# A change to a kernel

A Trainium2 kernel in raw Bass. Each change is traced through the code before it is run; then its result is given, and at the end why.

## The inputs

From the reference program:

~~~python
D_MODEL = 1024
BATCH = 1
SEQ = 512
DEPTH = 1
N_BRANCH = 4
BR_WIDTH = 512
CONV_K = 4
NORM_EPS = 1e-6
GDN_HEADS = 4
GDN_DK = 128
GDN_DV = 128
GDN_CHUNK = 64
GLA_HEADS = 4
GLA_DK = 64
GLA_DV = 128
GLA_LOWRANK = 16
GLA_GATE_NORMALIZER = 16.0
GLA_CHUNK = 64
SSD_HEADS = 8
SSD_HEADDIM = 64
SSD_STATE = 128
SSD_GROUPS = 2
SSD_CHUNK = 64
NSA_HEADS = 8
NSA_KV_HEADS = 2
NSA_HEADDIM = 64
CMP_BLOCK = 32
CMP_STRIDE = 16
SEL_BLOCK = 64
SEL_TOPK = 16
WINDOW = 512
NSA_QBLOCK = 64
FORCED_SCORE = 1e4
GDN_QK = GDN_HEADS * GDN_DK
GDN_V = GDN_HEADS * GDN_DV
GLA_K = GLA_HEADS * GLA_DK
GLA_V = GLA_HEADS * GLA_DV
SSD_INNER = SSD_HEADS * SSD_HEADDIM
SSD_BC = SSD_GROUPS * SSD_STATE
NSA_Q = NSA_HEADS * NSA_HEADDIM
NSA_KV = NSA_KV_HEADS * NSA_HEADDIM
D_IN = sum(w for _, w in IN_SPLITS)
F32 = jnp.float32
_first_inputs = first_inputs
_narrow_inputs = first_inputs
N_MEM = 256
ATTN_HEADS = 8
ATTN_HEAD_DIM = D_MODEL // 16
RET_HEADS = 4
RET_QK_DIM = D_MODEL // 16
def setup_inputs(seed=0):
    out = dict(first_inputs(seed))
    for name, value in second_inputs(seed + 1).items():
        if name != "x":
            out[name + "_2"] = value
    return out
def setup_inputs(seed=0):
    import zlib
    import numpy as np
    out = dict(_drawn_inputs(seed))
    spreads = {}
    factors = {'mem_2': 6.192,
     'norm_mix_w_2': 8.0,
     'attn_q_norm_w_2': 8.0,
     'attn_k_norm_w_2': 8.0,
     'ret_decay_f_2': 47.648,
     'ret_decay_b_2': 47.968,
     'ret_gn_w_2': 8.0,
     'norm_mem_w_2': 8.0,
     'norm_memkv_w_2': 8.0,
     'w_mq_2': 7.453,
     'w_mkv_2': 5.737,
     'mem_q_norm_w_2': 8.0,
     'mem_k_norm_w_2': 8.0,
     'w_mo_2': 5.932,
     'norm_moe_w_2': 8.0,
     'w_group_2': 3.023,
     'w_router_2': 2.929,
     'w_exp_gate_2': 2.768}
    for name, (base, spread) in spreads.items():
        noise = np.random.default_rng([zlib.crc32(name.encode()), seed]).standard_normal(out[name].shape)
        drawn = base * np.exp(spread * noise) if base else spread * noise
        out[name] = jnp.asarray(drawn.astype(out[name].dtype))
    for name, factor in factors.items():
        out[name] = (out[name] * factor).astype(out[name].dtype)
    return out
~~~

## The kernel

This version passes the check below. Parts that the changes do not touch are left out, as marked.

~~~python
import math
from contextlib import ExitStack
import numpy as np
import concourse.bass as bass
from concourse import mybir
F32 = mybir.dt.float32
I32 = mybir.dt.int32
U32 = mybir.dt.uint32
ALU = mybir.AluOpType
ACT = mybir.ActivationFunctionType
AX = mybir.AxisListType
P = 128
D = 1024
KD = D // P
SEQ = 512
NT = SEQ // P
# ... lines 17 to 34 left out
N_EXPERTS = 32
N_GROUPS = 4
FF = 512
SLOTS = 64
N_OVER = -(-((2 * SEQ - N_EXPERTS) // SLOTS) // 2) * 2
N_BLOCKS = N_EXPERTS + N_OVER
N_CMP = 31
SLOPES = [2.0 ** (-8.0 * (h + 1) / ALIBI_HEADS) for h in range(ALIBI_HEADS)]
BAND = SEQ + (NT - 1) * P
def shape_constants():
# ... lines 45 to 58 left out
    same = (p // 64) == (c // 64)
# ... lines 60 to 70 left out
    count = (a <= 64) * 1.0 + ((a % 4 == 0) & (a <= 256)) + (a % 16 == 0)
    t["mix_dist"] = -a
    t["mix_log"] = np.where(count > 0, np.log(np.maximum(count, 1)), MASKED)
    t["ahead"] = np.maximum(-dist, 0)
    t["ahead"] = np.maximum((band - (NT - 1) * P) - p, 0)
# ... lines 76 to 82 left out
    at = 0
    cols = []
    for k, v in t.items():
# ... lines 86 to 88 left out
        cols.append(v)
# ... lines 90 to 92 left out
        self.sem, self.n, self.base = sem, 0, 0
    def up(self, by=1):
        self.n += by
        return self.sem, by
    def at(self, k):
        return self.sem, self.base + k
    def now(self):
        return self.sem, self.n
class Core:
# ... lines 102 to 110 stand in the diff
        self.achain = n("scalar_step")
        self.gchain = n("gpsimd_step")
        self.ready = n("product_ready")
# ... lines 114 to 126 stand in the diff
    def ps(self, stack, name, shape=(P, SEQ), dt=F32):
# ... lines 128 to 134 stand in the diff
        at, n = self.const_at[name]
        return self.ins["shape_constants"][:, at:at + n]
def linker(eng, sig):
    def link(ins):
        ins.then_inc(*sig.up())
        eng.wait_ge(*sig.now())
        return ins
    return link
class Stream:
    def __init__(self, core, stack, slots, items):
# ... lines 145 to 151 stand in the diff
        _, _, a, b = self.items[n]
        return self.ring[:, n % self.slots, 0:a * b].rearrange("p (a b) -> p a b", a=a)
    def load(self, sp):
        n = self.issued
        key, src, _, _ = self.items[n]
        sp.dma_start(self.view(key), src).then_inc(*self.landed[n % self.slots].up(16))
        self.issued += 1
    def arrived(self, eng, key):
        n = self.at[key]
        eng.wait_ge(self.landed[n % self.slots].sem, 16 * (n // self.slots + 1))
    def refill(self, sp, key, wait=None):
        assert self.at[key] + self.slots == self.issued or self.issued >= len(self.items), key
        if self.issued < len(self.items):
            if wait:
                sp.wait_ge(*wait)
            self.load(sp)
def product_block(core, jobs, stream=None, loads=(), banks=6):
    nc = core.nc
    st = ExitStack()
    bank = [core.ps(st, f"bank{b}") for b in range(banks)]
# ... lines 172 to 174 left out
    for job in jobs:
        seen[job[2]] += 1
        nth.append(seen[job[2]])
    last_of = {}
    for j, job in enumerate(jobs):
        if job[0] is not None:
            last_of[job[0]] = j
    with core.block() as block:
        @block.sync
        def _(sp):
            for dst, src in loads:
                sp.dma_start(dst, src).then_inc(*core.dma.up(16))
            for key in sorted(last_of, key=lambda k: last_of[k]):
                stream.refill(sp, key, core.ready.at(last_of[key] + 1))
# ... lines 189 to 200 left out
        def reader(eng, which, chain):
            link = linker(eng, chain)
            if loads:
                eng.wait_ge(*core.dma.at(16 * len(loads)))
            for j, (_, _, e, read) in enumerate(jobs):
                if e == which:
                    eng.wait_ge(*core.ready.at(j + 1))
                    read(link, bank[j % banks]).then_inc(*free[which].up())
        @block.vector
        def _(dve):
            reader(dve, "v", core.vchain)
        @block.scalar
        def _(act):
            reader(act, "a", core.achain)
    st.close()
def sum_of(nc, out, pairs):
    for n, (lhsT, rhs) in enumerate(pairs):
        last = nc.tensor.matmul(out, lhsT, rhs, start=(n == 0), stop=(n == len(pairs) - 1))
    return last
def copy_on(nc, which, out, in_):
    return nc.vector.tensor_copy(out, in_) if which == "v" else nc.scalar.copy(out, in_)
def transpose_job(core, srcs, dst, which, gain=None, item=None):
# ... lines 223 to 225 left out
    def fill(bank):
        for i, s in enumerate(srcs):
            last = nc.tensor.transpose(bank[0:n, i * m:(i + 1) * m], s, core.ident[0:m, 0:m])
# ... lines 229 to 239 left out
def channel_major(core, stream, src, item, cols, m, ntok=SEQ, kd=KD):
# ... lines 241 to 245 left out
def token_major(core, stream, src, item, tile, cols, n, kd=KD):
# ... lines 247 to 251 left out
def rms_rows(core, src, tiles, dst):
# ... lines 253 to 259 left out
    with core.block() as block:
        @block.scalar
        def _(act):
            link = linker(act, core.achain)
            for t in range(tiles):
                link(nc.scalar.activation(sq[:], src[:, t, :], ACT.Square, accum_out=ss[:, t:t + 1]))
            nc.scalar.activation(rs[:], ss[:], ACT.Sqrt, scale=1.0 / D, bias=core.eps[:, 0:1]).then_inc(*rooted.up())
# ... lines 267 to 274 left out
def norm_to_channels(core, src, tiles, gain, hT, keep=None):
    st = ExitStack()
    xn = keep if keep is not None else core.sb(st, "normed", [P, tiles, D])
# ... lines 278 to 283 left out
def norm_channels(core, chunks, group, eps, gains, per_head, ntok=SEQ, mean=True):
# ... lines 285 to 291 left out
    bank = [core.ps(st, f"sums{b}") for b in range(2)]
# ... lines 293 to 337 left out
    bank = [core.ps(st, f"raw{b}") for b in range(4)]
# ... lines 339 to 344 left out
        def _(sp):
            for key in sorted(last_of, key=lambda k: last_of[k]):
                stream.refill(sp, key, core.ready.at(last_of[key] + 1))
# ... lines 348 to 371 left out
        def _(act):
            for j, (_, _, dst, w) in enumerate(chunks):
                act.wait_ge(*convolved.at(j + 1))
                nc.scalar.activation(dst, acc[:, j % 3, :], ACT.Silu,
                                     bias=bias[:, w:w + 1] if bias is not None else 0.0).then_inc(*activated.up())
    st.close()
def merge_branch(core, stream, hT, yT, n, merged):
# ... lines 379 to 382 left out
    gate = core.sb(st, "gate", [P, 3, SEQ])
    part = core.sb(st, "part", [P, 3, SEQ])
    gated, multiplied, added = core.sig("gate_ready"), core.sig("branch_gated"), core.sig("branch_added")
    jobs = [(half, t) for half in range(2) for t in range(NT)]
    w_br = stream.view(f"w_br{n}")
    with core.block() as block:
        @block.sync
        def _(sp):
            stream.refill(sp, f"merge{n}_0", core.ready.at(NT))
            stream.refill(sp, f"merge{n}_1", core.ready.at(2 * NT))
            stream.refill(sp, f"w_br{n}", None)
        @block.tensor
        def _(pe):
            stream.arrived(pe, f"w_br{n}")
            for j, (half, t) in enumerate(jobs):
                stream.arrived(pe, f"merge{n}_{half}")
                if j >= 3:
                    pe.wait_ge(*gated.at(j - 2))
# ... lines 401 to 405 left out
        def _(act):
            for j in range(len(jobs)):
# ... lines 408 to 410 left out
                nc.scalar.activation(gate[:, j % 3, :], gate_bank[j % 3][:], ACT.Sigmoid).then_inc(*gated.up())
        @block.vector
        def _(dve):
            for j, (half, t) in enumerate(jobs):
                dve.wait_ge(*gated.at(j + 1))
# ... lines 416 to 427 left out
def gate_with_z(core, stream, hT, item, y, out=None):
    nc = core.nc
    st = ExitStack()
    bank = [core.ps(st, f"z{b}") for b in range(4)]
    z = core.sb(st, "z", [P, 2, SEQ])
    gated, used = core.sig("z_ready"), core.sig("z_used")
    with core.block() as block:
        @block.sync
        def _(sp):
            stream.refill(sp, item, core.ready.at(NT))
        @block.tensor
        def _(pe):
            stream.arrived(pe, item)
            for t in range(NT):
                token_major(core, stream, hT, item, t, 0, SEQ)(bank[t]).then_inc(*core.ready.up())
        @block.scalar
        def _(act):
            for t in range(NT):
# ... lines 446 to 448 left out
                nc.scalar.activation(z[:, t % 2, :], bank[t][:], ACT.Silu).then_inc(*gated.up())
        @block.vector
        def _(dve):
            for t in range(NT):
                dve.wait_ge(*gated.at(t + 1))
                nc.vector.tensor_tensor(y[:, t, :], y[:, t, :], z[:, t % 2, :], ALU.mult).then_inc(*used.up())
# ... lines 455 to 489 left out
        def fill(bank, t=t):
# ... lines 491 to 528 left out
    bank = core.ps(st, "sums")
# ... lines 530 to 534 left out
        def _(pe):
            nc.tensor.matmul(bank[:, 0:n], upto, rate[:].rearrange("p t h -> p (t h)"), start=True, stop=True)
            nc.tensor.matmul(bank[:, n:2 * n], core.ones, rate[:].rearrange("p t h -> p (t h)"), start=True, stop=True
                             ).then_inc(*summed.up())
# ... lines 539 to 546 left out
        def _(act):
            act.wait_ge(*split.at(1))
            nc.scalar.activation(e_rest[:], tot[:], ACT.Exp)
            nc.scalar.activation(e_cum[:], cum[:], ACT.Exp)
            nc.scalar.activation(e_total[:].rearrange("p t h -> p (t h)"), bank[:, n:2 * n], ACT.Exp)
    st.close()
def gdn(core, stream, hT, dec, y):
# ... lines 554 to 561 left out
    inner = ExitStack()
# ... lines 563 to 566 left out
        def _(sp):
            sp.dma_start(taps[:], ins["conv_a"]).then_inc(*core.dma.up(16))
            sp.wait_ge(*core.dma.at(16))
# ... lines 570 to 581 left out
    inner = ExitStack()
    rows = [core.ps(inner, f"rows{b}") for b in range(2)]
# ... lines 584 to 595 left out
        def _(sp):
            sp.dma_start(strict[:], core.const("strict_bias")).then_inc(*core.dma.up(16))
            sp.dma_start(causal[:], core.const("causal_biasT")).then_inc(*core.dma.up(16))
# ... lines 599 to 649 left out
    inner = ExitStack()
# ... lines 651 to 656 left out
    first = [core.ps(psum_in, f"first{b}") for b in range(2)]
# ... lines 658 to 665 left out
        def _(sp):
            for lvl in range(7):
                sp.dma_start(level[:, lvl, :], core.const(f"level{lvl}")).then_inc(*core.dma.up(16))
            sp.wait_ge(*core.dma.at(16 * 7))
        @block.vector
        def _(dve):
            for t in range(NT):
                nc.vector.tensor_copy(four(inv[:, t, :]), core.ident.unsqueeze(1).to_broadcast([P, H, P]))
                nc.vector.tensor_copy(four(invT[:, t, :]), core.ident.unsqueeze(1).to_broadcast([P, H, P]))
# ... lines 675 to 736 left out
    scaled, solved, kept = core.sig("kv_scaled"), core.sig("kv_solved"), core.sig("kv_kept")
# ... lines 738 to 761 left out
        def _(act):
            for t in range(NT):
                act.wait_ge(*solved.at(t + 1))
                nc.scalar.copy(u[:, t, :], u_bank[t % 2][:])
                nc.scalar.copy(wT[:, t, :], w_bank[t % 2][:]).then_inc(*kept.up())
# ... lines 767 to 771 left out
    y_bank = [core.ps(psum_in, f"y{b}") for b in range(2)]
    s_bank = core.ps(psum_in, "ds")
# ... lines 774 to 810 left out
        def _(act):
            for t in range(NT):
                act.wait_ge(*stepped.at(t + 1))
                nc.scalar.copy(y[:, t, :], y_bank[t % 2][:]).then_inc(*written.up())
# ... lines 815 to 817 left out
def gla(core, stream, hT, gkT, y):
    nc, ins = core.nc, core.ins
    st = ExitStack()
    H, DK, DV = 4, 64, 128
# ... lines 822 to 831 left out
        def read(link, bank, t=t):
# ... lines 833 to 839 left out
        jobs.append((None, lambda bank, t=t: nc.tensor.matmul(bank[:, 0:256], gkT[:, t * P:(t + 1) * P], w_gk[:],
                                                              start=True, stop=True), "v",
                     lambda link, bank, t=t: nc.vector.tensor_tensor(gk[:, t, :], bank[:, 0:256], b_gk[:], ALU.add)))
    product_block(core, jobs, stream, loads=[(w_gk[:], ins["w_gk"][0]), (b_gk[:], ins["b_gk"].to_broadcast([P, 256]))]
                  + [(mats[:, i, :], core.const(x)) for i, x in enumerate(names)])
    inner = ExitStack()
# ... lines 846 to 849 left out
        def _(dve):
            link = linker(dve, core.vchain)
            dve.wait_ge(*logged.at(1))
            link(nc.vector.scalar_tensor_tensor(out=gk[:], in0=gk[:], scalar=0.0, in1=mag[:], op0=ALU.min, op1=ALU.subtract))
            nc.vector.tensor_scalar(gk[:], gk[:], 1.0 / 16.0, None, ALU.mult)
        @block.scalar
        def _(act):
            link = linker(act, core.achain)
            link(nc.scalar.activation(mag[:], gk[:], ACT.Abs))
            link(nc.scalar.activation(mag[:], mag[:], ACT.Exp, scale=-1.0))
            nc.scalar.activation(mag[:], mag[:], ACT.Ln, bias=core.one[:, 0:1]).then_inc(*logged.up())
    inner.close()
    inner = ExitStack()
# ... lines 863 to 880 left out
        def _(act):
            act.wait_ge(*summed.at(1))
            nc.scalar.activation(dec[:], tot[0:DK, 0:NT * H], ACT.Exp)
        @block.vector
        def _(dve):
            nc.vector.memset(state[:], 0.0)
    sums = [core.ps(inner, f"sums{b}") for b in range(3)]
# ... lines 888 to 914 left out
        near, far, y_bank, s_bank = (core.ps(psum_in, x) for x in ("near", "far", "y", "ds"))
# ... lines 916 to 951 left out
            def _(act):
                act.wait_ge(*stepped.at(1))
                nc.scalar.copy(y[:, t, :], y_bank[:])
# ... lines 955 to 957 left out
def ssd(core, stream, hT, dec, y):
    nc, ins = core.nc, core.ins
    st = ExitStack()
    H, HD = 8, 64
# ... lines 962 to 966 left out
    inner = ExitStack()
    xT = core.sb(inner, "xT", [P, 4, SEQ])
# ... lines 969 to 972 left out
        def _(sp):
            sp.dma_start(taps[:], ins["conv_c"]).then_inc(*core.dma.up(16))
            sp.dma_start(bias[:], ins["conv_bias_c"]).then_inc(*core.dma.up(16))
            sp.dma_start(skip[:], ins["d_skip_c"].to_broadcast([P, H])).then_inc(*core.dma.up(16))
            sp.wait_ge(*core.dma.at(48))
# ... lines 978 to 983 left out
    inner = ExitStack()
# ... lines 985 to 990 left out
    rows = [core.ps(inner, f"rows{b}") for b in range(2)]
# ... lines 992 to 994 left out
    per = lambda ap: ap.rearrange("p (h c) -> p h c", h=H)
# ... lines 996 to 999 left out
        def _(sp):
            sp.dma_start(causal[:], core.const("causal_biasT")).then_inc(*core.dma.up(16))
# ... lines 1002 to 1070 left out
        def _(act):
            for t in range(NT):
                act.wait_ge(*spread.at(t + 1))
                nc.scalar.activation(decay[:, t % 2], decay[:, t % 2], ACT.Exp).then_inc(*exped.up())
    inner.close()
    st.close()
def attention(core, jobs, tables=()):
# ... lines 1078 to 1090 left out
    scored, maxed, exped, transposed, turned, mixed, written, tabled = (core.sig(x) for x in names)
# ... lines 1092 to 1154 left out
                    link(nc.vector.tensor_scalar(inv[:, i:i + 1], inv[:, i:i + 1], job["gate"], None, ALU.mult))
# ... lines 1156 to 1193 left out
    at = (NT - 1 - tile) * P
    return table[:, at:at + n]
def nsa(core, stream, hT, gates, y):
    nc, ins = core.nc, core.ins
    st = ExitStack()
    HD = 64
# ... lines 1200 to 1206 left out
    inner = ExitStack()
# ... lines 1208 to 1237 left out
        jobs.append((None, lambda bank, c=c: sum_of(nc, bank[0:HD, 0:1], [(w1[c][:, l, :], pos[c][:, l:l + 1]) for l in range(32)]),
                     "a", lambda link, bank, i=i: nc.scalar.copy(pb[:, i:i + 1], bank[0:HD, 0:1])))
    for i, c in enumerate(("k", "v")):
        def fill(bank, c=c):
# ... lines 1242 to 1244 left out
        def read(link, bank, i=i, c=c):
# ... lines 1246 to 1251 left out
    product_block(core, jobs, loads=loads)
# ... lines 1253 to 1261 left out
    inner = ExitStack()
# ... lines 1263 to 1268 left out
        def _(sp):
            sp.dma_start(dist[:], core.const("causal_dist")).then_inc(*core.dma.up(16))
            sp.dma_start(cdist[:], core.const("cmp_dist")).then_inc(*core.dma.up(16))
            sp.wait_ge(*core.dma.at(32))
    jobs, tables = [], []
    for h in range(8):
        g, lo = h // 4, (h // 4) * HD
        rows = slice(lo, lo + HD)
# ... lines 1277 to 1280 left out
        for t in range(NT):
# ... lines 1282 to 1285 left out
            for b, (kT, vv) in enumerate(((ksT, vs), (kwT, vw))):
                n = (t + 1) * P
                jobs.append(dict(q=q, k=[kT[rows, 0:n]], n=n, bias=band_of(table[:, h % 2, :], t, n),
                                 v=[(P, vv[:, c, rows]) for c in range(t + 1)], dv=HD, out=out,
                                 gate=gates[:, t, 3 * h + 1 + b:3 * h + 2 + b], add=True, table=h))
# ... lines 1291 to 1296 left out
    for half, item in enumerate(items):
# ... lines 1298 to 1312 left out
        def _(dve):
            link = linker(dve, core.vchain)
            for t in range(NT):
                link(nc.vector.tensor_tensor(out[:, t, :], out[:, t, :], gain, ALU.mult))
                nc.vector.tensor_tensor(x[:, t, :], x[:, t, :], out[:, t, :], ALU.add)
def mixer(core, stream, hT, y):
    nc, ins = core.nc, core.ins
    st = ExitStack()
    HD = 64
# ... lines 1322 to 1334 left out
    product_block(core, jobs, stream, loads=[(half_ones[:], core.const("half_ones")), (gq[:], ins["mix_qk_gain"])])
    with core.block() as block:
        @block.vector
        def _(dve):
            nc.vector.tensor_scalar(gq[:, 0:1], gq[:, 0:1], HD ** -0.5, None, ALU.mult)
    norm_channels(core, [[qT[:, c, :]] for c in range(4)] + [[kT[:, c, :]] for c in range(4)], half_ones[:],
                  core.eps[:, 0:1], [gq[:, 0:1]] * 4 + [gq[:, 1:2]] * 4, HD)
    inner = ExitStack()
# ... lines 1343 to 1347 left out
        def _(sp):
            sp.dma_start(dist[:], core.const("mix_dist")).then_inc(*core.dma.up(16))
            sp.dma_start(logs[:], core.const("mix_log")).then_inc(*core.dma.up(16))
            sp.wait_ge(*core.dma.at(32))
    jobs, tables = [], []
    for h in range(8):
        lo = (h % 2) * HD
        rows = slice(lo, lo + HD)
# ... lines 1356 to 1371 left out
    ahead = core.sb(st, "ahead", [P, BAND])
# ... lines 1373 to 1385 left out
    product_block(core, jobs, stream, loads=[
        (lg[:, 0:4], ins["ret_decay_f_2"].to_broadcast([P, 4])), (lg[:, 4:8], ins["ret_decay_b_2"].to_broadcast([P, 4])),
        (ahead[:], core.const("ahead")), (behind[:], core.const("behind")), (gn[:], ins["ret_gn_w_2"].to_broadcast([P, SEQ]))])
# ... lines 1389 to 1408 left out
    inner = ExitStack()
    s_bank = [core.ps(inner, f"scores{b}") for b in range(4)]
    y_bank = [core.ps(inner, f"y{b}") for b in range(NT)]
    sT = core.sb(inner, "scoresT", [P, 2, NT, SEQ])
    scored, decayed, mixed, written = core.sig("ret_scored"), core.sig("ret_decayed"), core.sig("ret_mixed"), core.sig("ret_written")
    with core.block() as block:
# ... lines 1415 to 1446 left out
        def _(act):
            for j in range(H * NT):
                h, i = j // NT, j % NT
                act.wait_ge(*mixed.at(j + 1))
                nc.scalar.copy(y[:, i, SEQ + h * P:SEQ + (h + 1) * P], y_bank[i][:, 0:P]).then_inc(*written.up())
# ... lines 1452 to 1463 left out
    saved, core.eps = core.eps, core.gn_eps
    head_rms(core, ret, H, P, gn[:].rearrange("p (h w) -> p h w", h=H))
    core.eps = saved
    gate_with_z(core, stream, hT, "mix_rg", ret)
    st.close()
def cross_attention(core, stream, hT, memT, yT_or_y):
# ... lines 1470 to 1472 left out
    H, HD = 4, 256
# ... lines 1474 to 1479 left out
    for half in range(2):
# ... lines 1481 to 1483 left out
    for half in range(2):
# ... lines 1485 to 1487 left out
    for half in range(2):
        for t in range(2):
            jobs.append((f"mem_v{half}", token_major(core, stream, memT, f"mem_v{half}", t, 0, SEQ), "va"[t % 2],
                         lambda link, bank, half=half, t=t: copy_on(nc, "va"[t % 2], v[:, t, half * SEQ:(half + 1) * SEQ], bank[:])))
    product_block(core, jobs, stream, loads=[(g[:], ins["mem_qk_gain"])])
    with core.block() as block:
        @block.vector
        def _(dve):
            nc.vector.memset(zero[:], 0.0)
            nc.vector.tensor_scalar(g[:, 0:2], g[:, 0:2], HD ** -0.5, None, ALU.mult)
# ... lines 1498 to 1509 left out
def route(core, hT, w_route, slots, gates, over_expert, n_over):
    nc = core.nc
    st = ExitStack()
    sb = lambda n, s, dt=F32: core.sb(st, n, s, dt)
# ... lines 1514 to 1519 left out
    pick = [sb(f"pick{c}", [P, NT, N_EXPERTS]) for c in range(2)]
    both = sb("both", [P, NT, N_EXPERTS])
    jobs = []
    for t in range(NT):
        def fill(bank, t=t):
            return sum_of(nc, bank[:, 0:36], [(hT[:, k, t * P:(t + 1) * P], w_route[:, k, :]) for k in range(KD)])
        def read(link, bank, t=t):
# ... lines 1527 to 1530 left out
    product_block(core, jobs, loads=[(iota[:], core.const("iota")), (below[:], core.const("below"))])
    bc = lambda ap, n: ap.unsqueeze(2).to_broadcast([P, NT, n])
    row = lambda a, n: iota[:, a:a + n].unsqueeze(1).to_broadcast([P, NT, n])
# ... lines 1534 to 1568 left out
        def _(act):
            act.wait_ge(*chosen.at(1))
            nc.scalar.activation(diff[:], diff[:], ACT.Exp)
            nc.scalar.activation(gexp[:], gexp[:], ACT.Exp).then_inc(*exped.up())
    rank_bank, cnt_bank, base_bank = (core.ps(st, n) for n in ("ranks", "counts", "bases"))
    rank, cnt = sb("rank", [P, NT, N_EXPERTS]), sb("cnt", [N_EXPERTS, 1])
    more, over, incl = sb("more", [N_EXPERTS, 8]), sb("over", [N_EXPERTS, 1]), sb("incl", [N_EXPERTS, 1])
    past = sb("past", [N_EXPERTS, N_OVER])
    first, later = sb("first", [P, N_EXPERTS]), sb("later", [P, N_EXPERTS])
# ... lines 1578 to 1582 left out
    with core.block() as block:
        @block.tensor
        def _(pe):
# ... lines 1586 to 1588 left out
            sum_of(nc, cnt_bank[0:E, 0:1], [(both[:, t, :], core.ones[:, 0:1]) for t in range(NT)]).then_inc(*ranked.up())
            pe.wait_ge(*counted.at(1))
            nc.tensor.matmul(base_bank[:, 0:E], over[:, 0:1].to_broadcast([E, P]), below[0:E, 0:E], start=True, stop=True)
            nc.tensor.matmul(base_bank[0:E, E:E + 1], core.upto[0:E, 0:E], over[:], start=True, stop=True).then_inc(*based.up())
# ... lines 1593 to 1597 left out
        def _(dve):
# ... lines 1599 to 1602 left out
            nc.vector.tensor_reduce(over[:], more[:], AX.X, ALU.add).then_inc(*counted.up())
# ... lines 1604 to 1607 left out
            nc.vector.tensor_scalar(past[:], iota[0:E, 0:N_OVER], incl[:, 0:1], None, ALU.is_ge).then_inc(*compared.up())
# ... lines 1609 to 1621 left out
def moe(core, x, gain):
    nc, ins = core.nc, core.ins
    st = ExitStack()
    xn = core.sb(st, "xn", [P, NT, D])
    slots = core.sb(st, "slots", [P, NT, 2])
    slot_rows = core.sb(st, "slot_rows", [P, NT, 2], U32)
    gates = core.sb(st, "gates", [P, NT, 2])
    over = core.sb(st, "over_expert", [1, N_OVER + 1], I32)
    expert_rows = nc.dram_tensor("expert_rows", (N_BLOCKS * SLOTS, D), F32).ap()
# ... lines 1631 to 1635 left out
    view = {(kind, b): ring[kind, b][:].rearrange("p (k n) -> p k n", k=(KD if kind != "down" else 4))
            for b in range(2) for kind in kinds}
    landed = {(kind, b): core.sig(f"expert_{kind}{b}_landed") for b in range(2) for kind in kinds}
    zero = core.sb(st, "zero_rows", [P, D])
    cleared, cleared_dma = core.sig("zero_rows_cleared"), core.sig("overflow_rows_zeroed")
    with core.block() as block:
        @block.vector
        def _(dve):
            nc.vector.memset(zero[:], 0.0).then_inc(*cleared.up())
        @block.sync
        def _(sp):
            sp.wait_ge(*cleared.at(1))
            for r in range(N_EXPERTS * SLOTS, N_BLOCKS * SLOTS, P):
                sp.dma_start(expert_rows[r:r + P, :], zero[:]).then_inc(*cleared_dma.up(16))
            for e in range(2):
                for kind in kinds:
                    sp.dma_start(view[kind, e], w[kind][e]).then_inc(landed[kind, e].sem, 16)
    inner = ExitStack()
    hT = core.sb(inner, "hT", [P, KD, SEQ])
    w_route = core.sb(inner, "w_route", [P, KD, 36])
    norm_to_channels(core, x, NT, gain, hT, keep=xn)
    with core.block() as block:
        @block.sync
        def _(sp):
            sp.dma_start(w_route[:, :, 0:4], ins["w_group_2"][0].rearrange("(k p) n -> p k n", p=P)).then_inc(*core.dma.up(16))
            sp.dma_start(w_route[:, :, 4:36], ins["w_router_2"].rearrange("(k p) n -> p k n", p=P)).then_inc(*core.dma.up(16))
            sp.wait_ge(*core.dma.at(32))
    route(core, hT, w_route, slots, gates, over, None)
# ... lines 1664 to 1683 stand in the diff
        def _(sp):
            sp.dma_start(iota[:], core.const("iota")).then_inc(*core.dma.up(16))
# ... lines 1686 to 1764 stand in the diff
            with sp.Fori(0, PAIRS - 1) as i:
                for b in range(2):
                    load(sp, (i, 2 + b), b, bass.ds(i * 2 + 2 + b, 1))
# ... lines 1768 to 1853 stand in the diff
    fetched, added = core.sig("expert_rows_fetched"), core.sig("expert_rows_added")
    with core.block() as block:
        @block.gpsimd
        def _(pool):
            for t in range(NT):
                for c in range(2):
                    pool.indirect_dma_start(got[2 * t + c][:], None, expert_rows,
                                            bass.IndirectOffsetOnAxis(ap=slot_rows[:, t, c:c + 1], axis=0)
# ... lines 1862 to 1872 left out
def build_program(nc, ins, out, dbg=None, upto=99):
    core = Core(nc, ins, out, dbg)
    core.const_at = CONST_AT
    top = ExitStack()
    ident = core.sb(top, "ident", [P, P])
# ... lines 1878 to 1881 left out
    one = core.sb(top, "one", [P, 1])
    core.ident, core.ones, core.upto, core.eps, core.gn_eps, core.one = ident[:], ones[:], upto_m[:], eps, gn_eps, one
# ... lines 1884 to 1887 left out
    def cols(name, at, n, src=w_in):
# ... lines 1889 to 1892 left out
    def halves(name, src, base=0):
# ... lines 1894 to 1910 left out
                def _(sp):
                    sp.dma_start(core.dbg[name], ap).then_inc(*core.dma.up(16))
                    sp.wait_ge(*core.dma.at(16))
    xin = ins["x"][0].rearrange("(t p) d -> p t d", p=P)
    body = ExitStack()
# ... lines 1916 to 1927 left out
        def _(dve):
            nc.vector.memset(eps[:], EPS)
            nc.vector.memset(gn_eps[:], GN_EPS)
            nc.vector.memset(one[:], 1.0)
# ... lines 1932 to 1939 left out
    inner = ExitStack()
# ... lines 1941 to 1958 left out
    def finish_branch(n, y, head_norm, z, order):
        st = ExitStack()
        gain = core.sb(st, "gain", [P, SEQ])
        heads, width, src = head_norm
        if heads:
            with core.block() as block:
                @block.sync
                def _(sp):
                    sp.dma_start(gain[:, 0:width], src.to_broadcast([P, width])).then_inc(*core.dma.up(16))
                    sp.wait_ge(*core.dma.at(16))
# ... lines 1969 to 1998 left out
    inner = ExitStack()
    gain = core.sb(inner, "gain", [P, D])
    to_channels(core, merged, hT, KD)
    project_out(core, stream, hT, ("w_out0", "w_out1"), merged, False)
    with core.block() as block:
        @block.sync
        def _(sp):
            sp.dma_start(gain[:], ins["norm_post"].to_broadcast([P, D])).then_inc(*core.dma.up(16))
            sp.wait_ge(*core.dma.at(16))
# ... lines 2008 to 2023 left out
    inner = ExitStack()
# ... lines 2025 to 2028 left out
        def _(sp):
            sp.dma_start(mem[:], ins["mem_2"][0].rearrange("(t p) d -> p t d", p=P)).then_inc(*core.dma.up(16))
            sp.wait_ge(*core.dma.at(16))
# ... lines 2032 to 2043 left out
def finish_program(core, top, body, b, x):
    with core.block() as block:
        @block.sync
        def _(sp):
            sp.dma_start(core.out[0].rearrange("(t p) d -> p t d", p=P), x[:]).then_inc(*core.stored.up(16))
            sp.wait_ge(*core.stored.at(16))
# ... lines 2050 to 2082 left out
~~~

## The check

Each version is built for the chip and then run in the instruction-level simulator with its race detector on. The run must end, and the outputs must be finite and agree with the reference within bounds. A version can fail by a data race, a semaphore race, a deadlock, NaN or inf, wrong values, a read of memory that it has not written, or a refusal by the build. The simulator fills memory that was never written with NaN and refuses most reads of bytes that still belong to an earlier tile.

## Change 1, to the kernel above

~~~diff
--- before.py
+++ after.py
@@ -102,9 +102,9 @@
     def __init__(self, nc, ins, out, dbg=None):
         self.nc, self.ins, self.out, self.dbg = nc, ins, out, dbg or {}
         self.stack = ExitStack()
-        self.signals = []
+        self.counters = []
         self.names = {}
-        n = self.signal
+        n = self.new_counter
         self.dma = n("loads_landed")
         self.stored = n("stores_landed")
         self.vchain = n("vector_step")
@@ -114,13 +114,13 @@
         self.vfree = n("bank_read_by_vector")
         self.afree = n("bank_read_by_scalar")
         self.uid = 0
-    def signal(self, name):
+    def new_counter(self, name):
         s = Signal(self.stack.enter_context(self.nc.semaphore(name)))
-        self.signals.append(s)
+        self.counters.append(s)
         self.names[name] = s
         return s
     def sig(self, name):
-        return self.names[name] if name in self.names else self.signal(name)
+        return self.names[name] if name in self.names else self.new_counter(name)
     def sb(self, stack, name, shape, dt=F32):
         self.uid += 1
         return stack.enter_context(self.nc.sbuf_tensor(f"{name}_{self.uid}", shape, dt))
@@ -128,7 +128,7 @@
         self.uid += 1
         return stack.enter_context(self.nc.psum_tensor(f"{name}_{self.uid}", list(shape), dt))
     def block(self):
-        for s in self.signals:
+        for s in self.counters:
             s.base = s.n
         return self.nc.Block()
     def const(self, name):
@@ -145,7 +145,7 @@
         self.core, self.slots, self.items = core, slots, items
         self.ring = core.sb(stack, "weight_ring", [P, slots, 4096])
         self.at = {key: n for n, (key, _, _, _) in enumerate(items)}
-        self.landed = [core.signal(f"weights_in_slot{s}") for s in range(slots)]
+        self.landed = [core.new_counter(f"weights_in_slot{s}") for s in range(slots)]
         self.issued = 0
     def view(self, key):
         n = self.at[key]
@@ -1664,20 +1664,29 @@
     inner.close()
     inner = ExitStack()
     sb = lambda n, s, dt=F32: core.sb(inner, n, s, dt)
+    HB = SLOTS
+    top_half, low_half = slice(0, HB), slice(HB, P)
+    halves = (top_half, low_half)
     iota = sb("iota", [P, P])
     landed_mark = sb("landed_mark", [1, 1])
     rel = sb("slot_in_block", [P, NT, 2])
     pick = [[sb(f"pick{b}_{c}", [P, NT, SLOTS]) for c in range(2)] for b in range(2)]
+    picked_rows = [sb(f"picked_rows{b}", [P, SEQ]) for b in range(2)]
     xT = [sb(f"xT{b}", [P, KD, SLOTS]) for b in range(2)]
-    act_t = [sb(f"act{b}", [P, 4, SLOTS]) for b in range(2)]
-    gated = [sb(f"gated{b}", [P, 4, SLOTS]) for b in range(2)]
-    rows = [sb(f"rows{b}", [SLOTS, D]) for b in range(2)]
-    x_bank = [core.ps(inner, f"x{b}") for b in range(2)]
+    silu_up = [sb(f"silu{b}", [P, FF]) for b in range(2)]
+    inner_act = [sb(f"gated{b}", [P, FF]) for b in range(2)]
+    actT = [sb(f"actT{b}", [P, 4, SLOTS]) for b in range(2)]
+    rows = [sb(f"rows{b}", [P, SEQ]) for b in range(2)]
+    pick_bank = [core.ps(inner, f"picked{b}") for b in range(2)]
     h_bank = [core.ps(inner, f"h{b}") for b in range(2)]
-    y_bank = [[core.ps(inner, f"y{b}_{h}") for h in range(2)] for b in range(2)]
-    names = ("moe_picked", "moe_gathered", "moe_tokens", "moe_hidden", "moe_silu", "moe_gated", "moe_rows", "moe_rows_read")
+    y_bank = [core.ps(inner, f"y{b}") for b in range(2)]
+    xT_bank = core.ps(inner, "xT_turned")
+    actT_bank = core.ps(inner, "act_turned")
+    names = ("moe_picked", "moe_gathered", "moe_rows_kept", "moe_rows_turned", "moe_tokens", "moe_hidden", "moe_silu",
+             "moe_gated", "moe_act_turned", "moe_act_kept", "moe_rows", "moe_rows_read")
     pick_step = core.sig("moe_pick_step")
-    picked, gathered, tokens, hidden, silu, gated_s, rows_s, read_s = (core.sig(n) for n in names)
+    all_signals = [core.sig(n) for n in names]
+    picked, gathered, kept, turned, tokens, hidden, silu, gated, act_turned, act_kept, rows_s, read_s = all_signals
     stored = [core.sig(f"moe_rows_stored{b}") for b in range(2)]
     with core.block() as block:
         @block.sync
@@ -1686,79 +1695,116 @@
             sp.wait_ge(*core.dma.at(16))
         @block.vector
         def _(dve):
-            nc.vector.tensor_scalar(rel[:], slots[:], float(SLOTS), None, ALU.add).then_inc(read_s.sem, 1)
+            nc.vector.tensor_scalar(rel[:], slots[:], float(SLOTS), None, ALU.add)
+            for s in all_signals:
+                dve.sem_inc(s.sem, 1)
+            for s in stored:
+                dve.sem_inc(s.sem, 32)
             nc.vector.tensor_copy(slot_rows[:], slots[:])
+            for act_rows in inner_act:
+                nc.vector.memset(act_rows[:], 0.0)
     def count(j, per, more):
         i, c = j
         return i * (2 * per) + (c * per + more)
+    def passed(eng, signal, j, back=0):
+        eng.wait_ge(signal.sem, count(j, 1, 2 - back))
     def load(sp, j, b, expert):
         for kind in kinds:
-            sp.wait_ge((rows_s if kind == "down" else hidden).sem, count(j, 1, -1))
+            passed(sp, rows_s if kind == "down" else hidden, j, 2)
             sp.dma_start(view[kind, b], w[kind][expert].rearrange("e p k n -> (e p) k n")).then_inc(landed[kind, b].sem, 16)
+    def gather(pe, j, b, first=False):
+        passed(pe, picked, j)
+        if not first:
+            passed(pe, kept, j, 2)
+        for t in range(NT):
+            for h, half in enumerate(halves):
+                last = nc.tensor.matmul(pick_bank[b][half, :], pick[b][0][:, t, :], xn[:, t, h * SEQ:(h + 1) * SEQ],
+                                        start=(t == 0), stop=(t == NT - 1))
+        last.then_inc(gathered.sem, 1)
+    def turn_rows(pe, j, b, first=False):
+        passed(pe, kept, j)
+        if not first:
+            passed(pe, tokens, j, 1)
+        for c in range(KD // 2):
+            last = nc.tensor.transpose(xT_bank[:, c * P:(c + 1) * P], picked_rows[b][:, c * P:(c + 1) * P], core.ident)
+        last.then_inc(turned.sem, 1)
+    def expand(pe, j, b, uses, first=False):
+        passed(pe, tokens, j)
+        if not first:
+            passed(pe, gated, j, 2)
+        for kind in ("gate", "up"):
+            pe.wait_ge(landed[kind, b].sem, uses * 16)
+        for k in range(KD):
+            for kind, half in (("gate", top_half), ("up", low_half)):
+                last = nc.tensor.matmul(h_bank[b][half, :], xT[b][:, k, :], view[kind, b][:, k, :],
+                                        start=(k == 0), stop=(k == KD - 1))
+        last.then_inc(hidden.sem, 1)
+    def turn_act(pe, j, b, first=False):
+        passed(pe, gated, j)
+        if not first:
+            passed(pe, act_kept, j, 1)
+        for f in range(4):
+            last = nc.tensor.transpose(actT_bank[:, f * P:(f + 1) * P], inner_act[b][:, f * P:(f + 1) * P], core.ident)
+        last.then_inc(act_turned.sem, 1)
+    def contract(pe, j, b, uses, first=False):
+        passed(pe, act_kept, j)
+        if not first:
+            passed(pe, read_s, j, 2)
+        pe.wait_ge(landed["down", b].sem, uses * 16)
+        for f in range(4):
+            for h, half in enumerate(halves):
+                last = nc.tensor.matmul(y_bank[b][half, :], actT[b][:, f, :], view["down", b][:, f, h * SEQ:(h + 1) * SEQ],
+                                        start=(f == 0), stop=(f == 3))
+        last.then_inc(rows_s.sem, 1)
     def pick_tokens(dve, j, b, first=False):
         nc.vector.tensor_scalar(rel[:], rel[:], -float(SLOTS), None, ALU.add).then_inc(pick_step.sem, 1)
         dve.wait_ge(pick_step.sem, count(j, 3, 1))
         if not first:
-            dve.wait_ge(gathered.sem, count(j, 1, -1))
+            passed(dve, gathered, j, 2)
         for c in range(2):
             nc.vector.tensor_tensor(pick[b][c][:], iota[:, 0:SLOTS].unsqueeze(1).to_broadcast([P, NT, SLOTS]),
                                     rel[:, :, c:c + 1].to_broadcast([P, NT, SLOTS]), ALU.is_equal).then_inc(pick_step.sem, 1)
         dve.wait_ge(pick_step.sem, count(j, 3, 3))
         nc.vector.tensor_tensor(pick[b][0][:], pick[b][0][:], pick[b][1][:], ALU.add).then_inc(picked.sem, 1)
     def take_tokens(dve, j, b, first=False):
-        dve.wait_ge(gathered.sem, count(j, 1, 1))
+        passed(dve, turned, j)
         if not first:
-            dve.wait_ge(hidden.sem, count(j, 1, -1))
-        nc.vector.tensor_tensor(xT[b][:], x_bank[b][:].rearrange("p (k s) -> p k s", k=KD),
-                                gain.unsqueeze(2).to_broadcast([P, KD, SLOTS]), ALU.mult).then_inc(tokens.sem, 1)
+            passed(dve, hidden, j, 2)
+        nc.vector.tensor_tensor(xT[b][:].rearrange("p (h c) s -> p h c s", h=2),
+                                xT_bank[:].rearrange("p (c h s) -> p h c s", c=4, h=2),
+                                gain.rearrange("p (h c) -> p h c", h=2).unsqueeze(3).to_broadcast([P, 2, 4, SLOTS]),
+                                ALU.mult).then_inc(tokens.sem, 1)
     def gate_hidden(dve, j, b, first=False):
-        dve.wait_ge(silu.sem, count(j, 1, 1))
+        passed(dve, silu, j)
         if not first:
-            dve.wait_ge(rows_s.sem, count(j, 1, -1))
-        nc.vector.tensor_tensor(gated[b][:].rearrange("p k s -> p (k s)"), act_t[b][:].rearrange("p k s -> p (k s)"),
-                                h_bank[b][:, 256:512], ALU.mult).then_inc(gated_s.sem, 1)
-    def gather(pe, j, b, first=False):
-        pe.wait_ge(picked.sem, count(j, 1, 1))
+            passed(dve, act_turned, j, 2)
+        nc.vector.tensor_tensor(inner_act[b][low_half, :], silu_up[b][low_half, :], h_bank[b][low_half, :], ALU.mult
+                                ).then_inc(gated.sem, 1)
+    def keep_rows(act, j, b, first=False):
+        passed(act, gathered, j)
         if not first:
-            pe.wait_ge(tokens.sem, count(j, 1, -1))
-        for k in range(KD):
-            last = sum_of(nc, x_bank[b][:, k * SLOTS:(k + 1) * SLOTS],
-                          [(xn[:, t, k * P:(k + 1) * P], pick[b][0][:, t, :]) for t in range(NT)])
-        last.then_inc(gathered.sem, 1)
-    def expand(pe, j, b, uses, first=False):
-        pe.wait_ge(tokens.sem, count(j, 1, 1))
+            passed(act, turned, j, 2)
+        nc.scalar.copy(picked_rows[b][:], pick_bank[b][:]).then_inc(kept.sem, 1)
+    def take_silu(act, j, b, first=False):
+        passed(act, hidden, j)
         if not first:
-            pe.wait_ge(gated_s.sem, count(j, 1, -1))
-        for i, kind in enumerate(("gate", "up")):
-            pe.wait_ge(landed[kind, b].sem, uses * 16)
-            for f in range(4):
-                at = i * 256 + f * SLOTS
-                last = sum_of(nc, h_bank[b][:, at:at + SLOTS],
-                              [(view[kind, b][:, k, f * P:(f + 1) * P], xT[b][:, k, :]) for k in range(KD)])
-        last.then_inc(hidden.sem, 1)
-    def contract(pe, j, b, uses, first=False):
-        pe.wait_ge(gated_s.sem, count(j, 1, 1))
+            passed(act, gated, j, 2)
+        nc.scalar.activation(silu_up[b][low_half, :], h_bank[b][top_half, :], ACT.Silu).then_inc(silu.sem, 1)
+    def keep_act(act, j, b, first=False):
+        passed(act, act_turned, j)
         if not first:
-            pe.wait_ge(read_s.sem, count(j, 1, 0))
-        pe.wait_ge(landed["down", b].sem, uses * 16)
-        for h in range(2):
-            last = sum_of(nc, y_bank[b][h][0:SLOTS, :],
-                          [(gated[b][:, f, :], view["down", b][:, f, h * SEQ:(h + 1) * SEQ]) for f in range(4)])
-        last.then_inc(rows_s.sem, 1)
-    def take_silu(act, j, b, first=False):
-        act.wait_ge(hidden.sem, count(j, 1, 1))
-        if not first:
-            act.wait_ge(gated_s.sem, count(j, 1, -1))
-        nc.scalar.activation(act_t[b][:].rearrange("p k s -> p (k s)"), h_bank[b][:, 0:256], ACT.Silu).then_inc(silu.sem, 1)
-    def store_rows(act, j, b, uses, first=False):
-        act.wait_ge(rows_s.sem, count(j, 1, 1))
-        if not first:
-            act.wait_ge(stored[b].sem, (uses - 1) * 16)
-        nc.scalar.copy(rows[b][:, 0:SEQ], y_bank[b][0][0:SLOTS, :])
-        nc.scalar.copy(rows[b][:, SEQ:D], y_bank[b][1][0:SLOTS, :]).then_inc(read_s.sem, 1)
-        act.wait_ge(read_s.sem, count(j, 1, 2))
-        act.dma_start(expert_rows[bass.ds(count(j, SLOTS, 0), SLOTS), :], rows[b][:]).then_inc(stored[b].sem, 16)
+            passed(act, rows_s, j, 2)
+        nc.scalar.copy(actT[b][:], actT_bank[:].rearrange("p (f h s) -> p f h s", f=4, h=2)[:, :, 1, :]).then_inc(act_kept.sem, 1)
+    def store_rows(act, j, b, uses):
+        passed(act, rows_s, j)
+        act.wait_ge(stored[b].sem, uses * 32)
+        nc.scalar.copy(rows[b][:], y_bank[b][:]).then_inc(read_s.sem, 1)
+        passed(act, read_s, j)
+        for h, half in enumerate(halves):
+            act.dma_start(expert_rows[bass.ds(count(j, SLOTS, 0), SLOTS), h * SEQ:(h + 1) * SEQ], rows[b][half, :]
+                          ).then_inc(stored[b].sem, 16)
     PAIRS = N_EXPERTS // 2
+    END = (0, N_EXPERTS - 1)
     with core.block() as block:
         @block.sync
         def _(sp):
@@ -1768,86 +1814,98 @@
         @block.tensor
         def _(pe):
             gather(pe, (0, 0), 0, True)
+            turn_rows(pe, (0, 0), 0, True)
+            gather(pe, (0, 1), 1, True)
             expand(pe, (0, 0), 0, 1, True)
+            turn_rows(pe, (0, 1), 1)
+            turn_act(pe, (0, 0), 0, True)
             with pe.Fori(0, PAIRS - 1) as i:
                 for b, ahead in ((1, 0), (0, 1)):
                     j, before, after = (i, 1 + ahead), (i, ahead), (i, 2 + ahead)
-                    gather(pe, j, b)
+                    gather(pe, after, 1 - b)
                     contract(pe, before, 1 - b, i + 1)
                     expand(pe, j, b, i + 1 + ahead)
-            n = (0, N_EXPERTS - 1)
-            gather(pe, n, 1)
+                    turn_rows(pe, after, 1 - b)
+                    turn_act(pe, j, b)
             contract(pe, (0, N_EXPERTS - 2), 0, PAIRS)
-            expand(pe, n, 1, PAIRS)
-            contract(pe, n, 1, PAIRS)
+            expand(pe, END, 1, PAIRS)
+            turn_act(pe, END, 1)
+            contract(pe, END, 1, PAIRS)
         @block.vector
         def _(dve):
             pick_tokens(dve, (0, 0), 0, True)
+            pick_tokens(dve, (0, 1), 1, True)
             take_tokens(dve, (0, 0), 0, True)
-            pick_tokens(dve, (0, 1), 1, True)
+            pick_tokens(dve, (0, 2), 0)
             gate_hidden(dve, (0, 0), 0, True)
+            take_tokens(dve, (0, 1), 1, True)
             with dve.Fori(0, PAIRS - 1) as i:
                 for b, ahead in ((1, 0), (0, 1)):
-                    j, before, after = (i, 1 + ahead), (i, ahead), (i, 2 + ahead)
-                    take_tokens(dve, j, b)
-                    pick_tokens(dve, after, 1 - b)
+                    j, after, later = (i, 1 + ahead), (i, 2 + ahead), (i, 3 + ahead)
+                    pick_tokens(dve, later, b)
                     gate_hidden(dve, j, b)
-            take_tokens(dve, (0, N_EXPERTS - 1), 1)
-            gate_hidden(dve, (0, N_EXPERTS - 1), 1)
+                    take_tokens(dve, after, 1 - b)
+            gate_hidden(dve, END, 1)
         @block.scalar
         def _(act):
+            keep_rows(act, (0, 0), 0, True)
+            keep_rows(act, (0, 1), 1, True)
             take_silu(act, (0, 0), 0, True)
+            keep_act(act, (0, 0), 0, True)
             with act.Fori(0, PAIRS - 1) as i:
                 for b, ahead in ((1, 0), (0, 1)):
                     j, before, after = (i, 1 + ahead), (i, ahead), (i, 2 + ahead)
+                    keep_rows(act, after, 1 - b)
                     store_rows(act, before, 1 - b, i + 1)
                     take_silu(act, j, b)
+                    keep_act(act, j, b)
             store_rows(act, (0, N_EXPERTS - 2), 0, PAIRS)
-            take_silu(act, (0, N_EXPERTS - 1), 1)
-            store_rows(act, (0, N_EXPERTS - 1), 1, PAIRS)
+            take_silu(act, END, 1)
+            keep_act(act, END, 1)
+            store_rows(act, END, 1, PAIRS)
             for b in range(2):
-                act.wait_ge(stored[b].sem, 16 * PAIRS)
+                act.wait_ge(stored[b].sem, 32 * (PAIRS + 1))
+    def overflow(eng, body):
+        n_over = eng.value_load(over[0:1, N_OVER:N_OVER + 1], min_val=0, max_val=N_OVER)
+        with eng.Fori(0, N_OVER // 2) as i:
+            with eng.If(i * 2 < n_over):
+                for b in range(2):
+                    body(i, (i, N_EXPERTS + b), b)
     with core.block() as block:
         @block.sync
         def _(sp):
-            n_over = sp.value_load(over[0:1, N_OVER:N_OVER + 1], min_val=0, max_val=N_OVER)
-            with sp.Fori(0, N_OVER // 2) as i:
-                with sp.If(i * 2 < n_over):
-                    for b in range(2):
-                        expert = sp.value_load(over[0:1, bass.ds(i * 2 + b, 1)], min_val=0, max_val=N_EXPERTS - 1)
-                        load(sp, (i, N_EXPERTS + b), b, bass.ds(expert, 1))
+            def body(i, j, b):
+                expert = sp.value_load(over[0:1, bass.ds(i * 2 + b, 1)], min_val=0, max_val=N_EXPERTS - 1)
+                load(sp, j, b, bass.ds(expert, 1))
+            overflow(sp, body)
         @block.tensor
         def _(pe):
-            n_over = pe.value_load(over[0:1, N_OVER:N_OVER + 1], min_val=0, max_val=N_OVER)
-            with pe.Fori(0, N_OVER // 2) as i:
-                with pe.If(i * 2 < n_over):
-                    for b in range(2):
-                        j = (i, N_EXPERTS + b)
-                        gather(pe, j, b)
-                        expand(pe, j, b, i + PAIRS + 1)
-                        contract(pe, j, b, i + PAIRS + 1)
-        @block.vector
-        def _(dve):
-            n_over = dve.value_load(over[0:1, N_OVER:N_OVER + 1], min_val=0, max_val=N_OVER)
-            with dve.Fori(0, N_OVER // 2) as i:
-                with dve.If(i * 2 < n_over):
-                    for b in range(2):
-                        j = (i, N_EXPERTS + b)
-                        pick_tokens(dve, j, b)
-                        take_tokens(dve, j, b)
-                        gate_hidden(dve, j, b)
+            def body(i, j, b):
+                gather(pe, j, b)
+                turn_rows(pe, j, b)
+                expand(pe, j, b, i + PAIRS + 1)
+                turn_act(pe, j, b)
+                contract(pe, j, b, i + PAIRS + 1)
+            overflow(pe, body)
+        @block.vector
+        def _(dve):
+            def body(i, j, b):
+                pick_tokens(dve, (i, N_EXPERTS + b + 1), 1 - b)
+                take_tokens(dve, j, b)
+                gate_hidden(dve, j, b)
+            overflow(dve, body)
         @block.scalar
         def _(act):
             act.wait_ge(*cleared_dma.now())
-            n_over = act.value_load(over[0:1, N_OVER:N_OVER + 1], min_val=0, max_val=N_OVER)
-            with act.Fori(0, N_OVER // 2) as i:
-                with act.If(i * 2 < n_over):
-                    for b in range(2):
-                        j = (i, N_EXPERTS + b)
-                        take_silu(act, j, b)
-                        store_rows(act, j, b, i + PAIRS + 1)
-                        act.wait_ge(stored[b].sem, (i + PAIRS + 1) * 16)
+            def body(i, j, b):
+                keep_rows(act, j, b)
+                take_silu(act, j, b)
+                keep_act(act, j, b)
+                store_rows(act, j, b, i + PAIRS + 1)
+                act.wait_ge(stored[b].sem, (i + PAIRS + 2) * 32)
+                if b == 1:
                     nc.scalar.copy(landed_mark[:], iota[0:1, 0:1])
+            overflow(act, body)
     inner.close()
     inner = ExitStack()
     got = [core.sb(inner, f"got{b}", [P, D]) for b in range(2 * NT)]
~~~

### Trace

1. The diff, hunk by hunk.
 - Renames: `signals` becomes `counters` and `signal` becomes `new_counter`, in `__init__`, `sig`, `block` and `Stream`.
 - Buffers: new `picked_rows`, `silu_up`, `inner_act`, `actT`, and `rows` as [P, SEQ]. PSUM: `pick_bank`×2, `h_bank`×2, `y_bank`×2, `xT_bank`, `actT_bank`. Four more semaphores.
 - Set-up block: each signal gets +1, `stored` gets +32, and `inner_act` is cleared.
 - Stage functions: gather, turn_rows, expand, turn_act and contract on TensorE; pick, take and gate on VectorE; keep_rows, silu, keep_act and store on ScalarE.
 - Main schedule and overflow loop rewritten, with picking one block further ahead.

2. Renames. Every printed use of the old names is changed. Lines 2050 to 2082 and others are left out, so no claim is made on them.

3. Space. PSUM is 2+2+2+1+1 = 8 banks of 2 KiB; the old version used 2+2+4 = 8. In SBUF, per partition: `picked_rows` +4 KiB, silu +2, gated +2, `actT` +2, `rows` −4, so +6 KiB. The new inner stack is about 26.5 KiB. After `inner.close()` the later `got` takes 8 × 4 = 32 KiB above the same outer tensors, so a larger peak already fits.

4. Counting. `passed` waits for 2i + c + 2 − back, and each signal starts at 1. With back 0, block c needs c+2 = 1 + (c+1) increments, which is blocks 0..c done. With back 2 it needs blocks 0..c−2; with back 1, blocks 0..c−1. Trip i=0, `contract` of block 0 waits `read_s` ≥ 0, true at once. `gate_hidden` of block 1 waits `act_turned` ≥ 1, met by the preset. At i=7, b=1, block 15: `passed(pe, gated, j)` is 14+1+2 = 17 = 1+16. Consistent.

5. Are the presets ordered with the later increments? They sit in an earlier block, on one engine, as the old preset of `read_s` did; the next block's engines start after it. For `stored`, the Trainium skill asks that a DMA semaphore be 0 at first DMA use and be waited for at multiples of 16. Here it starts at 32. The waits are 32·uses, each the exact total of all earlier transfers: use 1 waits 32, use 2 waits 64 after two transfers of 16, and the end waits 32·17 = 544 = 32 + 16·32. Both transfers of a pair are fully awaited before the next pair, so no partial count can pass. The preset remains a small risk against that rule, but no printed arithmetic breaks.

6. Layout of gather. `pick_bank[b][half, :]` is [64, 512]; the stationary operand is [128, 64] and the moving one [128, 512]. Top rows hold features 0..511, low rows 512..1023. Do the interleaved groups clear each other? The skill's zero region is bank × written quadrants: the top half is quadrants 0–1, the low half 2–3. They are independent, and a 64-wide output at partition 64 is an allowed column start. The same holds for `h_bank` and `y_bank`. The increment on the last matmul suffices, since matmuls complete in program order.

7. Layout of turn_rows. Transpose c puts partition p of chunk c at column c·128+p. Columns are thus (c h s), with feature (4h+c)·128+d. `take_tokens` reads "p (c h s) -> p h c s" and writes xT index k=(h c). The gain is viewed as (h c) too. For h=1, c=2: k=6, feature 768+d, as before. The operands have three free dims, which the skill's three 3-D patterns of tensor_tensor hold, and only one input is PSUM.

8. Layout of the hidden step. Gate products are in the top half of `h_bank`, up products in the low half. `silu_up[b][low_half, :]` takes input from partitions 0–63 and writes 64–127. Is the shift legal? Both starts are quadrant starts with 64 lanes; the skill treats input and output start quadrants as separate and forbids nothing here. `gate_hidden` then has all operands on 64–127. `turn_act` reads all 128 rows of `inner_act`: the top half was zeroed by the memset, so no NaN enters. `[:, :, 1, :]` selects columns 64..127 of each chunk, the real slots. `contract` gives output columns 0–511 on top and 512–1023 below, and the store writes those two column ranges of the same 64 rows.

9. Reuse of buffers, each tested for a missing wait.
 - `pick[b]`: pick waits `gathered` back 2.
 - `pick_bank`: gather waits `kept` back 2.
 - `picked_rows`: keep_rows waits `turned` back 2.
 - `xT_bank` (single): turn_rows waits `tokens` back 1.
 - `xT[b]`: waits `hidden` back 2.
 - `h_bank`: waits `gated` back 2, which follows silu.
 - `silu_up`: `gated` back 2. `inner_act`: `act_turned` back 2.
 - `actT_bank` (single): `act_kept` back 1. `actT[b]`: `rows_s` back 2.
 - `y_bank`: `read_s` back 2. `rows`: `stored`.
 - The `first=True` calls omit only waits that have nothing to protect. All close.

10. Deadlock. Prologue: TensorE runs G0, TR0, G1, E0, TR1, TA0; VectorE P0, P1, TT0, P2, GH0, TT1; ScalarE KR0, KR1, TS0, KA0. G0 frees KR0, then TR0; TT0 frees E0; KR1 needs G1, which precedes E0. TS0, GH0, TA0, KA0 follow. TR1 needs KR1 and TT0, and TT1 needs TR1, which precedes TA0.
 Step j: TensorE G(j+1), C(j−1), E(j), TR(j+1), TA(j); VectorE P(j+2), GH(j), TT(j+1); ScalarE KR(j+1), SR(j−1), TS(j), KA(j). G(j+1) needs P(j+1) from the step before; SR(j−1) needs C(j−1), earlier than E(j); TS(j), GH(j), TA(j), KA(j) chain forward. TR(j+1) does not wait on GH(j). No cycle. The last loop step is j=30, and the epilogue runs C30, E31, TA31, C31 against SR30, TS31, KA31, SR31.

11. Weight loads. Block 2's gate load waits `hidden` ≥ 2, met by E0; its down load waits `rows_s` ≥ 2, met by C0 in step 1, before E(2). `expand` uses: block 2i+1 has i+1, block 2i+2 in slot 0 has i+2. Correct.

12. Overflow. The main loop picks up to block 2·14+4 = 32. The body then picks 33+2i+b into slot 1−b, parity matching, `pick_step` staying sequential. P33 waits `gathered` for block 31, done in the main block. `expand` of 32 waits use 17. `store_rows` ends with (i+18)·32 = 32 + 32·(i+17), exact. The `rel` tensor has lost its increment, but its reader is in a later block, like that of the adjacent `slot_rows` copy.

13. Weighing. No fault appears on the printed lines. Residual risks are the preset of the DMA semaphore, the partition shift of the Silu activation and unseen uses of the renamed members. The riskiest new access is the single `xT_bank`, rewritten every block; `passed(pe, tokens, j, 1)` closes it. The forecast is a pass.

Verdict before the run: it passes the check (chance of passing: 83 in 100).

### Result

The version passed the check.

## Why change 1 passed

A near version failed with a data race:

~~~text
PsumBankConflict: PSUM bank conflict (core 0): PE WRITE(xT_turned_591) and the earlier PE WRITE(xT_turned_591) both use PSUM bank 6, partitions 0-31, and nothing orders them: the earlier instruction is PE instruction #3796 and engine PE is only synchronized with PE instructions through #3792. PSUM collision: two Tensor Engine matmuls from different row tiles (stationary operands at SBUF partitions 0 and 64, tiling mode 64x128) write the same PSUM bank quadrant (partitions 0-127 and 0-127) without ordering. The PE array runs different row tiles of one tiling mode concurrently; on trn2 this is NRT error 1004 (PSUM_COLLISION) at 4 or more fp32 columns per matmul and silently wrong sums at 1-2 c [cut]
~~~

From that version to this one (the hunks that bear on the fault; 2 others are left out):

~~~diff
--- before.py
+++ after.py
@@ -1702,4 +1702,6 @@
                 dve.sem_inc(s.sem, 32)
             nc.vector.tensor_copy(slot_rows[:], slots[:])
+            for act_rows in inner_act:
+                nc.vector.memset(act_rows[:], 0.0)
     def count(j, per, more):
         i, c = j
@@ -1724,8 +1726,6 @@
         if not first:
             passed(pe, tokens, j, 1)
-        for k in range(KD):
-            half = halves[k // 4]
-            last = nc.tensor.transpose(xT_bank[:, k * HB:(k + 1) * HB], picked_rows[b][half, (k % 4) * P:(k % 4 + 1) * P],
-                                       core.ident[half, half])
+        for c in range(KD // 2):
+            last = nc.tensor.transpose(xT_bank[:, c * P:(c + 1) * P], picked_rows[b][:, c * P:(c + 1) * P], core.ident)
         last.then_inc(turned.sem, 1)
     def expand(pe, j, b, uses, first=False):
@@ -1772,6 +1771,8 @@
         if not first:
             passed(dve, hidden, j, 2)
-        nc.vector.tensor_tensor(xT[b][:], xT_bank[:].rearrange("p (k s) -> p k s", k=KD),
-                                gain.unsqueeze(2).to_broadcast([P, KD, SLOTS]), ALU.mult).then_inc(tokens.sem, 1)
+        nc.vector.tensor_tensor(xT[b][:].rearrange("p (h c) s -> p h c s", h=2),
+                                xT_bank[:].rearrange("p (c h s) -> p h c s", c=4, h=2),
+                                gain.rearrange("p (h c) -> p h c", h=2).unsqueeze(3).to_broadcast([P, 2, 4, SLOTS]),
+                                ALU.mult).then_inc(tokens.sem, 1)
     def gate_hidden(dve, j, b, first=False):
         passed(dve, silu, j)
~~~

The place most likely to break is the turning of `picked_rows` into the single bank `xT_bank`. The near version transposed each 64-partition half on its own: `picked_rows[b][half, ...]` against `core.ident[half, half]`, for `half = halves[k // 4]`. Its stationary operands therefore started at SBUF partitions 0 and 64. The message names exactly that: "stationary operands at SBUF partitions 0 and 64, tiling mode 64x128", both writing `xT_turned_591`, bank 6, with no ordering between them.

The deciding rule is in the message and in the skill's PSUM page: two TensorE writes from different row tiles of one tiling mode may not meet in one bank × quadrant without synchronisation, and queue order is not enough.

The passing line is `nc.tensor.transpose(xT_bank[:, c * P:(c + 1) * P], picked_rows[b][:, c * P:(c + 1) * P], core.ident)`. It contracts over all 128 partitions, so there is one row tile. The (c h s) column order that follows is undone in `take_tokens`.

`turn_act` likewise transposes all 128 rows in the passing version; its near form is not printed, and the printed message does not concern it. Reading all 128 rows of `inner_act` also takes in the rows that only the new memset fills, as `gate_hidden` writes only `low_half`.

The trace in hindsight. The forecast was right. Steps 7 and 8 checked the layout of the wide transposes, and step 8 found the memset that zeroes the top half of `inner_act`, which `turn_act` reads. Step 6 tested clearing between halves ("They are independent"), but those matmuls are column tiles. No step asked whether the transposes into one bank come from different row tiles, which is what the near version got wrong; step 9 closed `xT_bank` only by `passed(pe, tokens, j, 1)`.

Step 12's adjacent-copy remark and step 2's unseen uses leaned on unprinted or analogous lines. The result settles the doubts over the preset of `stored` and the partition-shifted Silu for the simulator only; on a chip, not run.

To carry over. When a change splits TensorE work by partition halves, check whether the halves divide the contraction rows or the output columns: row tiles of one tiling mode starting at partitions 0 and 64 must not write one PSUM bank quadrant unordered, while outputs in different quadrants may share a bank.
